# A change to a kernel

A Trainium2 kernel in raw Bass. Each change is traced through the code before it is run; then its result is given, and at the end why.

## The inputs

From the reference program:

~~~python
D_MODEL = 1024
BATCH = 1
SEQ = 1024
DEPTH = 1
DEC_BATCH = 1
DEC_SEQ = 256
PAST_LEN = 128
D_MIX = D_MODEL
HEAD_DIM = 64
D_ATTN = D_MIX // 2
N_HEADS = D_ATTN // HEAD_DIM
N_KV_HEADS = 2
Q_PER_KV = N_HEADS // N_KV_HEADS
D_KV = N_KV_HEADS * HEAD_DIM
D_CONV = D_MIX - D_ATTN
CONV_WIDTH = 31
CONV_PAD = CONV_WIDTH // 2
D_IN = D_ATTN + 2 * D_KV + 2 * D_CONV
N_EXPERTS = 16
CAPACITY_FACTOR = 2
D_EXPERT = D_MODEL
GRID_W = 64
ROPE_THETA = 10000.0
ROPE_AXIS_DIM = HEAD_DIM // 2
Q_BLOCK = 128
EPS = 1e-6
kernel_name = "hybrid_conformer_axialgqa_ec_moe_encoder"
_drawn_inputs = setup_inputs
def setup_inputs(seed: int = 0) -> dict:
    key = jax.random.key(seed)
    ks = jax.random.split(key, 24)
    f32 = jnp.float32
    nrm = lambda k, shape, sc: jax.random.normal(k, shape, f32) * sc
    D = D_MODEL
    return {
        "x_prompt": nrm(ks[0], (BATCH, SEQ, D), 1.0),
        "x_sample": nrm(ks[1], (DEC_BATCH, DEC_SEQ, D), 1.0),
        "c_prompt": nrm(ks[2], (BATCH, D), 1.0),
        "c_sample": nrm(ks[3], (DEC_BATCH, D), 1.0),
        "ada_w": nrm(ks[4], (DEPTH, D, 6 * D), 0.5 * D ** -0.5),
        "ada_b": nrm(ks[5], (DEPTH, 6 * D), 0.02),
        "norm_mix": 1.0 + nrm(ks[6], (DEPTH, D), 0.05),
        "w_in": nrm(ks[7], (DEPTH, D, D_IN), D ** -0.5),
        "q_norm": 1.0 + nrm(ks[8], (DEPTH, HEAD_DIM), 0.05),
        "k_norm": 1.0 + nrm(ks[9], (DEPTH, HEAD_DIM), 0.05),
        "conv_w": nrm(ks[10], (DEPTH, CONV_WIDTH, 1, D_CONV), CONV_WIDTH ** -0.5),
        "conv_b": nrm(ks[11], (DEPTH, D_CONV), 0.02),
        "conv_ln_g": 1.0 + nrm(ks[12], (DEPTH, D_CONV), 0.05),
        "conv_ln_b": nrm(ks[13], (DEPTH, D_CONV), 0.02),
        "w_out": nrm(ks[14], (DEPTH, D_MIX, D), D_MIX ** -0.5),
        "norm_ffn": 1.0 + nrm(ks[15], (DEPTH, D), 0.05),
        "w_router": nrm(ks[16], (DEPTH, D, N_EXPERTS), D ** -0.5),
        "w_gate": nrm(ks[17], (DEPTH, N_EXPERTS, D, D_EXPERT), D ** -0.5),
        "w_up": nrm(ks[18], (DEPTH, N_EXPERTS, D, D_EXPERT), D ** -0.5),
        "w_down": nrm(ks[19], (DEPTH, N_EXPERTS, D_EXPERT, D), D_EXPERT ** -0.5),
    }
def setup_inputs(seed=0):
    import zlib
    import numpy as np
    out = dict(_drawn_inputs(seed))
    spreads = {}
    factors = {'ada_b': 3.94,
     'norm_mix': 6.786,
     'q_norm': 8.0,
     'k_norm': 8.0,
     'conv_b': 8.0,
     'conv_ln_g': 7.046,
     'conv_ln_b': 8.0,
     'norm_ffn': 5.212}
    for name, (base, spread) in spreads.items():
        noise = np.random.default_rng([zlib.crc32(name.encode()), seed]).standard_normal(out[name].shape)
        drawn = base * np.exp(spread * noise) if base else spread * noise
        out[name] = __import__('jax').numpy.asarray(drawn.astype(out[name].dtype))
    for name, factor in factors.items():
        out[name] = (out[name] * factor).astype(out[name].dtype)
    return out
~~~

## The kernel

This version passes the check below. Parts that the changes do not touch are left out, as marked.

~~~python
from contextlib import ExitStack
import numpy as np
import concourse.bass as bass
from concourse import mybir
F32 = mybir.dt.float32
F32R = mybir.dt.float32r
U32 = mybir.dt.uint32
ACT = mybir.ActivationFunctionType
ALU = mybir.AluOpType
AX = mybir.AxisListType
P = 128
D = 1024
KC = D // P
SP_TOK, SS_TOK = 1024, 256
TOK = SP_TOK + SS_TOK
NT = TOK // P
NPAIR = NT // 2
HD = 64
NH = 8
NKV = 2
QPK = NH // NKV
DA = NH * HD
DKV = NKV * HD
DC = D - DA
CC = DC // P
TAPS = 31
PAD = TAPS // 2
D_IN = DA + 2 * DKV + 2 * DC
NQKV = DA + 2 * DKV
NE = 16
CAP_P = 2 * SP_TOK // NE
CAP_S = 2 * SS_TOK // NE
CAP = CAP_P + CAP_S
EPS = 1e-6
LOWEST = -1.0
A_PROMPT = PAD
A_SAMPLE = PAD + SP_TOK + 2 * PAD
A_LEN = A_SAMPLE + SS_TOK + PAD
A_ROW = A_LEN + 4
C_SAMPLE = SP_TOK + 2 * PAD
FIRST = 3 * P
SPANS = ((C_SAMPLE, SS_TOK), (0, FIRST), (FIRST, SP_TOK - FIRST))
PROMPT_TILES = SP_TOK // P
SHIFT1, SCALE1, GATE1, SHIFT2, SCALE2, GATE2 = (i * KC for i in range(6))
ADA_BLOCK = 512
STRIP = 32
ADA_SETS = ((SHIFT1, 4), (GATE1, 4), (SCALE2, 4))
ROW_C, ROW_NMIX, ROW_NFFN, ROW_CB, ROW_LG, ROW_LB, ROW_AB = 0, 16, 24, 32, 36, 40, 44
ROWS = ROW_AB + 48
def encoder_layer(nc, x_p, x_s, c_p, c_s, ada_w, ada_b, norm_mix, w_in, q_norm, k_norm, conv_w, conv_b,
                  ln_g, ln_b, w_out, norm_ffn, w_router, w_gate, w_up, w_down, rope_cos, rope_sin,
                  y_p, y_s):
    xn_p = nc.dram_tensor("xn_prompt", (SP_TOK, D), F32).ap()
    xn_s = nc.dram_tensor("xn_sample", (SS_TOK, D), F32).ap()
# ... lines 55 to 60 left out
    def put(name, shape, dt, offset):
        return nc.alloc_sbuf_tensor_at(name, shape, dt, offset=offset)
    def keep(name, shape, dt=F32):
        n = int(np.prod(shape[1:])) * 4
        t = put(name, shape, dt, at["small"])
        at["small"] += (n + 31) // 32 * 32
        assert at["small"] <= Z1
        return t
# ... lines 69 to 146 left out
    HALF = SP_TOK // 2
    HT = HALF // P
    LOW2 = 32
    RANKED = LOW2 + NE
    FILLED = 2 * LOW2
    JOINT = FILLED + NE
    JOINT_FROM = (CAP_P - CAP_S) // 8
# ... lines 154 to 165 left out
    NPH = 3
    STREAM = NPH * KC
    RING = STREAM // 2
# ... lines 169 to 191 left out
    with ExitStack() as ctx:
        two = [ctx.enter_context(nc.psum_tensor(f"banks{2 * i}", [P, 2, 512], F32)) for i in range(4)]
        def bank(k):
            return two[k // 2][:, k % 2, :]
        def sem(name):
            return ctx.enter_context(nc.semaphore(name))
# ... lines 198 to 318 left out
        hid_hi_ready = sem("hid_hi_ready")
        hid_lo_ready = sem("hid_lo_ready")
        sil_s_ready = sem("sil_s_ready")
        hid_s_ready = sem("hid_s_ready")
# ... lines 323 to 336 left out
        def order(key, uses):
            turn_at[key] = n_turns[0]
            n_turns[0] += uses
# ... lines 340 to 348 left out
        ON_ACT = 2 * NPAIR - 3
        def turn_bank(p, i):
            return (0, 1, 4, 5)[i] if p == 0 else (turn_at["x", p] + i) % 2
        def group(p):
            return 1 if p == NPAIR - 1 else 0
        def pair(p):
            return (p + NPAIR - 1) % NPAIR
        def tile(q):
            return 2 * pair(q // 2) + q % 2
        def x_rows(p):
            src = x_s[0] if group(p) else x_p[0, 2 * P * p:2 * P * (p + 1), :]
            return src.rearrange("(a q) d -> q a d", q=P)
        def a_cols(p):
            return A_SAMPLE if group(p) else A_PROMPT + 2 * P * p
        def attention_phases():
            n = 0
            prompt, sample = (0, SP_TOK // P), (SP_TOK // P, SS_TOK // P)
            for j, (t0, nt) in ((0, prompt), (0, sample), (1, sample), (1, prompt)):
                yield j, t0, nt, n
                n += nt
        phases = list(attention_phases())
        STEPS = sum(ph[2] for ph in phases)
        HEADS_ALL = STEPS * QPK
        steps = [(j, t0 + l, t0, nt, l) for j, t0, nt, _ in phases for l in range(nt)]
        assert len(steps) == STEPS
        def mixed_by(q):
            return (phases[3][3] + q if q < PROMPT_TILES else phases[2][3] + q - PROMPT_TILES) + 1
        STAT_BANK = (((3, 0, SS_TOK),), ((6, 0, FIRST),), ((4, 0, 512), (5, 512, SP_TOK - FIRST)))
        def tile_parts(t_mix, t_c, q):
            s = 0 if q >= PROMPT_TILES else 1 if q < FIRST // P else 2
            o = P * (q - (PROMPT_TILES, 0, FIRST // P)[s])
            return t_mix[:, :, P * q:P * (q + 1)], t_c[s][:, :, o:o + P]
# ... lines 381 to 384 left out
            def ada_cols(s):
                c, n = ADA_SETS[s]
                return slice(P * c, P * c + ADA_BLOCK * n)
# ... lines 388 to 443 left out
            def load_down(e, before=None):
                for i in range(KC // 2):
                    if before is not None:
                        sp.wait_ge(chunk_used, before + 2 * KC + 2 * i + 2)
                    pair = slice(2 * i, 2 * i + 2)
                    sp.dma_start(raw[2][:, pair, :], down_view[e, :, pair, :]).then_inc(raw_loaded[4 + i // 2], 16)
# ... lines 450 to 487 left out
        def _(pool):
# ... lines 489 to 561 left out
            y_s_strips = y_s[0].rearrange("t (j c) -> (t j) c", j=4)
            def expert(e, more):
                if more:
                    pool.wait_ge(xs_turned, e + 1)
                    pool.wait_ge(x_turned, 2 * e + 2)
                    fetch(e + 1, 4 * e + 4)
                pool.tensor_copy(i_now[:, 2:3], i_top_p[:, bass.ds(e, 1)]).then_inc(idx_copied, 1)
                pool.tensor_copy(i_now[:, 3:4], i_row_s[:, bass.ds(e, 1)]).then_inc(idx_copied, 1)
                pool.wait_ge(idx_copied, 4 * e + (6 if more else 4))
                pool.wait_ge(y_s_ready, e + 1)
                pool.sem_inc(pool_steps, 1)
# ... lines 573 to 584 left out
        def _(act):
# ... lines 586 to 639 left out
            def sigmoid(p, i):
                n = CC * p + i
                act.wait_ge(u_ready, n + 1)
                if n >= 2:
                    act.wait_ge(u_gated, n - 1)
                act.activation(sig[:, n % 2, :], bank(2 + n % 2)[:, 256:512], ACT.Sigmoid).then_inc(sig_ready, 1)
# ... lines 646 to 678 left out
            def squares(s):
                for c in range(CC):
                    act.wait_ge(centred, CC * s + c + 1)
                    act.activation(sq_c[s][:, c, :], c_t[s][:, c, :], ACT.Square).then_inc(squared, 1)
            def root(s):
                act.wait_ge(var_ready, s + 1)
                for b, c0, c1 in STAT_BANK[s]:
                    last = act.activation(rt_c[s][:, c0:c1], bank(b)[:, 0:c1 - c0], ACT.Sqrt, scale=1.0 / DC, bias=eps_col[:, :])
                last.then_inc(root_ready, 1)
            def silu_span(s):
                for c in range(CC):
                    act.wait_ge(scaled, CC * s + c + 1)
                    act.activation(c_t[s][:, c, :], c_t[s][:, c, :], ACT.Silu, scale=cols[:, ROW_LG + c:ROW_LG + c + 1],
                                   bias=cols[:, ROW_LB + c:ROW_LB + c + 1]).then_inc(conv_out, 1)
            def gate_row_out(n):
                act.wait_ge(gate_rows_ready, n + 1)
                act.activation(gate1_row[:, n // 2, 512 * (n % 2):512 * (n % 2) + 512], bank(4 + n % 2), ACT.Copy).then_inc(gate_rows_copied, 1)
# ... lines 696 to 706 left out
            def exponent(n, h, nk):
                act.wait_ge(max_ready, n + 1)
                if n >= 2 * QPK:
                    act.wait_ge(sums_inverted, n // QPK - 1)
                act.activation(probs[:, h % 2, 0:P * nk], two[h % 2][:, :, :].rearrange("p b n -> p (b n)")[:, 0:P * nk], ACT.Exp,
                               bias=negmax[:, h:h + 1], accum_out=sums[:, n // QPK % 2, h:h + 1]).then_inc(probs_ready, 1)
# ... lines 713 to 720 left out
            def inv_rows_out(s):
                act.wait_ge(inv_spread, s + 1)
                if s:
                    act.wait_ge(mixed, s)
                act.activation(inv_rows[:, :, :], bank(6 + s % 2)[:, 256:256 + 2 * P].rearrange("p (c q) -> p c q", c=2), ACT.Copy).then_inc(inv_rows_copied, 1)
            def high_weights(k):
                act.wait_ge(w_out_loaded, 16)
                act.wait_ge(scores_ready, HEADS_ALL)
                act.activation(w_hi[:, k, :], w_out_sb[:, k, :], ACT.Copy).then_inc(w_hi_ready, 1)
# ... lines 730 to 769 left out
            def xn_out(q):
                act.wait_ge(x1_recip, q + 1)
                act.activation(xn2[:, q % 2, :], x1[:, q % 2, :], ACT.Copy, scale=rs_x[:, q:q + 1]).then_inc(xn2_late, 1)
# ... lines 773 to 780 left out
            def logits_out(p):
                act.wait_ge(logits_ready, p + 1)
                act.activation(logits_t[:, 2 * P * p:2 * P * (p + 1)], bank(6)[:, 0:2 * P], ACT.Copy).then_inc(logits_copied, 1)
# ... lines 784 to 795 left out
            def exp_logits(g, v):
                act.wait_ge(router_shifted, g + 1)
                act.activation(v, v, ACT.Exp).then_inc(router_exp, 1)
# ... lines 799 to 812 left out
            def split_high(e, c):
                ph, k = c // KC, c % KC
                act.wait_ge(raw_loaded[c // 4], (32 if ph == 2 else 64) * (e + 1))
                act.wait_ge(chunk_used, STREAM * e + c + 1)
                act.activation(high[c % RING][:, :], raw[ph][:, k, :], ACT.Copy).then_inc(hi_ready, 1)
            def silu_strips(e, h):
                act.wait_ge(strips_done, STREAM * e + KC * (h + 1))
                act.activation(sil_s[2 * CAP_S:4 * CAP_S, h, :], bank(6)[0:2 * CAP_S, 256 * h:256 * h + 256], ACT.Silu).then_inc(sil_s_ready, 1)
            def silu_rows(e, h):
                act.wait_ge(chunk_used, RING + STREAM * e + KC * (h + 1))
                act.activation(hid[:, 512 * h:512 * h + 512], bank(2 * h), ACT.Silu).then_inc(sil_ready, 1)
            def hid_high(e, h):
                act.wait_ge(hid_turned, 2 * e + h + 1)
                act.activation(hid_hi[:, 4 * h:4 * h + 4, :], bank(7).rearrange("p (k q) -> p k q", k=4), ACT.Copy).then_inc(hid_hi_ready, 1)
            def strips_hid(e):
                act.wait_ge(hs_turned, e + 1)
                act.activation(hs_t[:, :, :], bank(7)[:, 0:KC * CAP_S].rearrange("p (k q) -> p k q", k=KC), ACT.Copy).then_inc(hs_copied, 1)
            def strips_x(e):
                act.wait_ge(xs_turned, e + 1)
                for k in range(KC):
                    last = act.activation(xs_t[:, k, :], bank(7)[:, CAP_S * k:CAP_S * (k + 1)], ACT.Identity,
                                          scale=a2[:, k, 1:2], bias=mod[:, SHIFT2 + k, 1:2])
                last.then_inc(xs_scaled, 1)
            def x_high(e, h):
                act.wait_ge(x_scaled, 2 * e + h + 1)
                act.activation(x_hi[:, 4 * h:4 * h + 4, :], x_full[:, 4 * h:4 * h + 4, :], ACT.Copy).then_inc(x_hi_ready, 1)
# ... lines 839 to 849 left out
            silu_strips(0, 0)
            def expert(e, more):
                for c in range(8, 14):
                    split_high(e, c)
# ... lines 854 to 863 left out
                split_high(e, 20)
                if more:
                    strips_x(e + 1)
                split_high(e, 21)
# ... lines 868 to 870 left out
                split_high(e, 23)
                if more:
                    x_high(e + 1, 0)
                    x_high(e + 1, 1)
# ... lines 875 to 883 left out
        def _(pe):
# ... lines 885 to 908 left out
            def mod_turn(s, out):
                r = STRIP * ADA_SETS[s][1]
                pe.wait_ge(rows_copied, s + 1)
                for i in range(4):
                    last = pe.transpose(bank(out)[:, P * i:P * i + r], mod_rows[0:r, P * i:P * (i + 1)], ident[0:r, 0:r])
                last.then_inc(rows_turned, 1)
# ... lines 915 to 996 left out
            def turn_last_q():
                for a in range(2):
                    for i in range(3):
                        turn_q(NPAIR - 1, a, i)
                pe.wait_ge(qkv_copied, 2 * NT)
            def mean(s):
                for c in range(CC):
                    pe.wait_ge(conv_done[s], CC * (TAPS - 1) + c + 1)
                    for b, c0, c1 in STAT_BANK[s]:
                        last = pe.matmul(bank(b)[:, 0:c1 - c0], ones[:, :], c_t[s][:, c, c0:c1], start=(c == 0), stop=(c == CC - 1))
                last.then_inc(mean_ready, 1)
            def variance(s):
                pe.wait_ge(squared, CC * (s + 1))
                for c in range(CC):
                    for b, c0, c1 in STAT_BANK[s]:
                        last = pe.matmul(bank(b)[:, 0:c1 - c0], ones[:, :], sq_c[s][:, c, c0:c1], start=(c == 0), stop=(c == CC - 1))
                last.then_inc(var_ready, 1)
            def mod_row(out, row, c, n):
                return pe.matmul(out, ident[:, row:row + 1].to_broadcast([P, out.shape[0]]), mod_rows[:, c:c + n], start=True, stop=True)
            def gate_row(n):
                g, half = n // 2, n % 2
                if n >= 2:
                    pe.wait_ge(gate_rows_copied, n - 1)
                mod_row(bank(4 + n % 2), STRIP * half + g, 0, 512).then_inc(gate_rows_ready, 1)
# ... lines 1021 to 1113 left out
                        last = pe.matmul(two[q % 2][:, half, :], s, w[:, k, 512 * half:512 * half + 512],
                                         start=(k == 0 and i == 0), stop=(k == KC - 1 and i == 2))
                if half == 1 and k1 == KC:
                    last.then_inc(mix_ready, 1)
            def turn_x1(p):
                pe.wait_ge(x1_ready, 2 * p + 2)
                for i in range(4):
                    n = 4 * p + i
                    if n >= 2:
                        pe.wait_ge(t2_free[n % 2], n // 2)
                    for c in range(2):
                        for a in range(2):
                            last = pe.transpose(bank(4 + n % 2)[:, 256 * c + P * a:256 * c + P * (a + 1)],
                                                x1[:, a, P * (2 * i + c):P * (2 * i + c + 1)], ident[:, :])
                    last.then_inc(t2_ready[n % 2], 1)
            def route(p):
                for b in range(2):
                    pe.wait_ge(t2_free[b], 2 * p + 2)
                if p:
                    pe.wait_ge(logits_copied, p)
                scaled_router = router if group(p) else router_p
                for k in range(KC):
                    j = k % 4
                    last = pe.matmul(bank(6)[STRIP * j:STRIP * (j + 1), 0:2 * P], scaled_router[:, k, :], h2_t[:, k, :],
                                     start=(k < 4), stop=(k >= KC - 4))
                last.then_inc(logits_ready, 1)
            def turn_logits(p):
                pe.wait_ge(logits_copied, p + 1)
                for t in range(2 * p, 2 * p + 2):
                    i = 2 * (t % HT) + t // HT if t < 2 * HT else t
                    last = pe.matmul(bank(7)[:, NE * i:NE * (i + 1)], logits_t[:, P * t:P * (t + 1)], pick[:, :], start=True, stop=True)
                return last
            pe.wait_ge(w_lo_ready, KC)
            pe.wait_ge(mixed, STEPS)
            pe.wait_ge(router_loaded, 16)
            pe.wait_ge(pick_made, 3)
            def make_bias():
                pe.wait_ge(router_split, 4)
                for k in range(KC):
                    last = pe.matmul(bank(7)[:, NE * NT:NE * (NT + 2)], ones[:, :], router_b[:, k, :, :].rearrange("p g e -> p (g e)"),
                                     start=(k == 0), stop=(k == KC - 1))
                last.then_inc(bias_made, 1)
            for p in range(NPAIR - 1):
                project_out(2 * p, 0)
                if p:
                    pe.wait_ge(root_ready, 3)
                    turn_x1(p - 1)
                project_out(2 * p, 1)
                if p == 1:
                    make_bias()
                if p:
                    route(p - 1)
                project_out(2 * p + 1, 0)
                if p:
                    turn_logits(p - 1)
                project_out(2 * p + 1, 1)
            project_out(2 * NPAIR - 2, 0, 0, 6)
            turn_x1(NPAIR - 2)
            project_out(2 * NPAIR - 2, 0, 6, KC)
            route(NPAIR - 2)
            project_out(2 * NPAIR - 2, 1, 0, 2)
            turn_logits(NPAIR - 2).then_inc(logits_turned, 1)
            project_out(2 * NPAIR - 2, 1, 2, KC)
            pe.wait_ge(aff_ready, 1)
            pe.wait_ge(padding_made, 1)
            for i in range(HT):
                last = pe.transpose(bank(6)[0:FILLED, P * i:P * (i + 1)], aff_h[:, i, :, :].rearrange("p h e -> p (h e)"), ident[:, :])
            last.then_inc(aff_turned, 1)
            project_out(2 * NPAIR - 1, 0)
            project_out(2 * NPAIR - 1, 1)
            pe.sem_inc(chunk_used, RING)
            pe.wait_ge(mix_gated, NT - 1)
            for h in range(2):
                mod_row(bank(h), STRIP * (2 + h), 0, 512).then_inc(gate2_made, 1)
            turn_x1(NPAIR - 1)
            pe.wait_ge(aff_copied, 1)
            route(NPAIR - 1)
            turn_logits(NPAIR - 1).then_inc(logits_turned, 1)
            pe.wait_ge(mix_gated, NT)
            for j in range(4):
                last = mod_row(bank(3)[STRIP * j:STRIP * (j + 1), 0:256], STRIP * (2 + j // 2) + 1, 256 * (j % 2), 256)
            last.then_inc(gate2_made, 1)
            pe.wait_ge(aff_ready, 2)
            for t in range(SP_TOK // P, NT):
                o = 256 + P * (t - SP_TOK // P)
                last = pe.transpose(bank(7)[0:NE, o:o + P], aff_r[:, t - SP_TOK // P, :], ident[:, :])
            last.then_inc(aff_turned, 1)
            pe.wait_ge(gate2_ready, 3)
            pe.wait_ge(top_float, 2)
            for i in range(2):
                last = pe.transpose(bank(0)[:, NE * i:NE * (i + 1)], top_s4[:, i, :, :].rearrange("e j q -> e (j q)"), ident[0:NE, 0:NE])
            last.then_inc(top_turned, 1)
            pe.wait_ge(top_float, 4)
            for i in range(2):
                last = pe.transpose(bank(1)[:, RANKED * i:RANKED * (i + 1)], top_p[0:RANKED, i, :], ident[0:RANKED, 0:RANKED])
            last.then_inc(top_turned, 1)
            pe.wait_ge(top_copied, 1)
            pe.wait_ge(flip_made, 2)
            pe.matmul(bank(4)[:, 0:2 * NE], flip[:, :], top_sb[:, :, LOW2:RANKED], start=True, stop=True).then_inc(top_flipped, 1)
            def chunk(e, c, s_hi_k, s_lo_k, b):
                ph, k = c // KC, c % KC
                w_high, w_low = high[c % RING], low[ph][:, k, :]
                pe.wait_ge(hi_ready, STREAM * e + c + 1)
                for h in range(2):
                    half = slice(512 * h, 512 * h + 512)
                    pe.matmul(bank(b + h), s_hi_k, w_high[:, half], start=(k == 0), stop=False)
                    pe.matmul(bank(b + h), s_lo_k, w_high[:, half], start=False, stop=False)
                pe.wait_ge(lo_ready, STREAM * e + c + 1)
                for h in range(2):
                    half = slice(512 * h, 512 * h + 512)
                    last = pe.matmul(bank(b + h), s_hi_k, w_low[:, half], start=False, stop=(k == KC - 1))
                last.then_inc(chunk_used, 1)
            def gate_up(e, h, k):
                chunk(e, KC * h + k, x_hi[:, k, :], x_lo[:, k, :], 2 * h)
            def down(e, k):
                chunk(e, 2 * KC + k, hid_hi[:, k, :], hid_lo[:, k, :], 4)
            def strips(e, ph):
                o = 256 if ph == 1 else 0
                for k in range(KC):
                    c = KC * ph + k
                    if ph < 2:
                        s = xs_t[:, k, :]
                    else:
                        s = hs_t[:, 4 * (k // 4) + 2 * (k % 2) + k % 4 // 2, :]
                    if k % 4 == 0:
                        pe.wait_ge(raw_loaded[c // 4], (32 if ph == 2 else 64) * (e + 1))
                    for j in range(4):
                        last = pe.matmul(bank(6)[STRIP * j:STRIP * (j + 1), o:o + 256], s, raw[ph][:, k, 256 * j:256 * j + 256],
                                         start=(k == 0), stop=(k == KC - 1))
                    last.then_inc(strips_done, 1)
            def turn_hid(e, h):
                pe.wait_ge(hid_ready, 2 * e + h + 1)
                for i in range(4):
                    last = pe.transpose(bank(7)[:, P * i:P * (i + 1)], hid[:, P * (4 * h + i):P * (4 * h + i + 1)], ident[:, :])
                last.then_inc(hid_turned, 1)
            def turn_strips(e):
                pe.wait_ge(hid_s_ready, 2 * e + 2)
                pe.wait_ge(hid_lo_ready, 2 * e + 1)
                pe.sem_inc(pe_steps, 1)
                for h in range(2):
                    for i in range(2):
                        n = 2 * h + i
                        last = pe.transpose(bank(7)[:, 2 * CAP_S * n:2 * CAP_S * (n + 1)], hid_s[:, h, P * i:P * (i + 1)],
                                            ident[0:2 * CAP_S, 0:2 * CAP_S])
                last.then_inc(hs_turned, 1)
            def turn_xs(e):
                pe.wait_ge(gathered_s, 16 * e + 16)
                pe.sem_inc(pe_steps, 1)
                for k in range(KC):
                    last = pe.transpose(bank(7)[:, CAP_S * k:CAP_S * (k + 1)], xg_s[:, P * k:P * (k + 1)], ident[0:CAP_S, 0:CAP_S])
                last.then_inc(xs_turned, 1)
            def turn_x_rows(e):
                pe.wait_ge(gathered_p, 16 * e + 16)
                for h in range(2):
                    for i in range(4):
                        k = 4 * h + i
                        last = pe.transpose(bank(h)[:, P * i:P * (i + 1)], xg_p[:, P * k:P * (k + 1)], ident[:, :])
                    last.then_inc(x_turned, 1)
            def expert(e, more):
                pe.wait_ge(x_lo_ready, 2 * e + 2)
                for k in range(4):
                    gate_up(e, 0, k)
                pe.wait_ge(hid_s_ready, 2 * e + 1)
                strips(e, 1)
                for k in range(4, KC):
                    gate_up(e, 0, k)
                gate_up(e, 1, 0)
                gate_up(e, 1, 1)
                turn_hid(e, 0)
                gate_up(e, 1, 2)
                gate_up(e, 1, 3)
                turn_strips(e)
                gate_up(e, 1, 4)
                pe.wait_ge(hs_copied, e + 1)
                strips(e, 2)
                gate_up(e, 1, 5)
                if more:
                    turn_xs(e + 1)
                gate_up(e, 1, 6)
                gate_up(e, 1, 7)
                pe.wait_ge(y_p_ready, e + 1)
                down(e, 0)
                if more:
                    pe.wait_ge(xs_scaled, e + 2)
                down(e, 1)
                turn_hid(e, 1)
                if more:
                    turn_x_rows(e + 1)
                down(e, 2)
                down(e, 3)
                pe.wait_ge(hid_lo_ready, 2 * e + 2)
                if more:
                    pe.wait_ge(y_s_ready, e + 1)
                    strips(e + 1, 0)
                for k in range(4, KC):
                    down(e, k)
            turn_xs(0)
            turn_x_rows(0)
            pe.wait_ge(xs_scaled, 1)
            strips(0, 0)
            with pe.Fori(0, NE - 1) as e:
                expert(e, True)
            expert(NE - 1, False)
        @block.vector
        def _(dve):
            dve.wait_ge(cols_turned, 1)
            dve.tensor_copy(cols[:, :], bank(0)[:, 0:ROWS]).then_inc(cols_ready, 1)
            dve.tensor_copy(taps[:, :, :], bank(0)[:, 128:128 + CC * TAPS].rearrange("p (c t) -> p c t", c=CC)).then_inc(cols_ready, 1)
            def make_tables():
                dve.wait_ge(gains_loaded, 64)
                dve.tensor_scalar(gains[:, 0, :], gains[:, 0, :], HD ** -0.5, None, ALU.mult).then_inc(gains_scaled, 1)
                dve.wait_ge(gains_scaled, 1)
                dve.tensor_scalar(ngains[:, :, :], gains[:, :, :], -1.0, None, ALU.mult).then_inc(gains_scaled, 1)
                dve.wait_ge(gains_scaled, 2)
                for g in range(2):
                    gain = gains[:, g, :].rearrange("p (i b) -> p i b", b=2)
                    ngain = ngains[:, g, :].rearrange("p (i b) -> p i b", b=2)
                    out_c = rope_c[:, :, g, :].rearrange("p t (i b) -> p t i b", b=2)
                    out_s = rope_s[:, :, g, :].rearrange("p t (i b) -> p t i b", b=2)
                    def over_tiles(v):
                        return v.unsqueeze(1).to_broadcast([P, 8, HD // 2])
                    for b in range(2):
                        dve.tensor_tensor(out_c[:, :, :, b], cos_sb[:, :, :], over_tiles(gain[:, :, b]), ALU.mult).then_inc(tables_ready, 1)
                    dve.tensor_tensor(out_s[:, :, :, 0], sin_sb[:, :, :], over_tiles(ngain[:, :, 1]), ALU.mult).then_inc(tables_ready, 1)
                    dve.tensor_tensor(out_s[:, :, :, 1], sin_sb[:, :, :], over_tiles(gain[:, :, 0]), ALU.mult).then_inc(tables_ready, 1)
            def norm_x(p):
                dve.wait_ge(x_root, p + 1)
                dve.reciprocal(rs_x[:, 0:2], rt_x[:, 0:2]).then_inc(x_recip, 1)
                dve.wait_ge(x_recip, p + 1)
                for a in range(2):
                    dve.tensor_scalar(x_in[:, a, :], x_in[:, a, :], rs_x[:, a:a + 1], None, ALU.mult).then_inc(x_normed, 1)
            norm_x(0)
            dve.wait_ge(rows_turned, 1)
            dve.wait_ge(cols_ready, 2)
            def mod_cols(s, turned=7):
                c0, nb = ADA_SETS[s]
                for j in range(nb):
                    c = c0 + 4 * j
                    bias = cols[:, ROW_AB + c:ROW_AB + c + 4].unsqueeze(2).to_broadcast([P, 4, 2])
                    turn = bank(turned).rearrange("p (i r) -> p i r", i=4)[:, :, STRIP * j:STRIP * j + 2]
                    last = dve.tensor_tensor(mod[:, c:c + 4, :], turn, bias, ALU.add)
                last.then_inc(mod_ready, 1)
            mod_cols(0)
            dve.wait_ge(mod_ready, 1)
            def scale_of(out, norm_row, scale_col):
                gain = cols[:, norm_row:norm_row + KC].unsqueeze(2).to_broadcast([P, KC, 2])
                dve.scalar_tensor_tensor(out=out[:, :, :], in0=mod[:, scale_col:scale_col + KC, :], scalar=1.0, in1=gain,
                                         op0=ALU.add, op1=ALU.mult).then_inc(scale_ready, 1)
            scale_of(a1, ROW_NMIX, SCALE1)
            dve.wait_ge(scale_ready, 1)
            def x_out(p, i):
                g = group(pair(p))
                n = turn_at["x", p] + i
                dve.wait_ge(t_ready[n % 2], n // 2 + 1)
                for c in range(2):
                    k = 2 * i + c
                    last = dve.tensor_scalar(h_t[:, (p + 1) % 2, k, :], bank(turn_bank(p, i))[:, 256 * c:256 * (c + 1)], a1[:, k, g:g + 1],
                                             mod[:, SHIFT1 + k, g:g + 1], ALU.mult, ALU.add)
                last.then_inc(t_free[n % 2], 1)
            def low_out(p, a, i):
                t = tile(2 * p + a)
                n = turn_at["q", p, a] + i
                dve.wait_ge(high_ready, 3 * (2 * p + a) + i + 1)
                if i < 2:
                    src = bank(n % 2)[0:HD, :].rearrange("d (h q) -> d h q", h=4)
                    last = dve.tensor_tensor(q_st[HD:P, t, 4 * i:4 * i + 4, :], src,
                                             q_st[0:HD, t, 4 * i:4 * i + 4, :].bitcast(F32), ALU.subtract)
                else:
                    src = bank(n % 2)[0:HD, 0:NKV * P].rearrange("d (j q) -> d j q", j=NKV)
                    for lo in (0, HD):
                        last = dve.tensor_tensor(k_lo[lo:lo + HD, :, P * t:P * (t + 1)], src,
                                                 k_hi[0:HD, :, P * t:P * (t + 1)].bitcast(F32), ALU.subtract)
                last.then_inc(t_free[n % 2], 1)
            def qk_norm(q):
                a = q % 2
                dve.wait_ge(sq_ready, q + 1)
                dve.tensor_reduce(ss_q[:, a, :], sq[:, :, :], AX.X, ALU.add).then_inc(sq_summed, 1)
                dve.wait_ge(q_root, q + 1)
                dve.reciprocal(rs_q[:, a, :], rt_q[:, a, :]).then_inc(q_recip, 1)
                dve.wait_ge(q_recip, q + 1)
                dve.tensor_tensor(qk[a][:, :, :], qk[a][:, :, :], rs_q[:, a, :].unsqueeze(2).to_broadcast([P, 10, HD]),
                                  ALU.mult).then_inc(q_normed, 1)
                dve.wait_ge(q_normed, q + 1)
                for g, h0, nh in ((0, 0, NH), (1, NH, NKV)):
                    tab = rope_c[:, tile(q) % 8, g:g + 1, :].to_broadcast([P, nh, HD])
                    dve.tensor_tensor(rot1[:, h0:h0 + nh, :], qk[a][:, h0:h0 + nh, :], tab, ALU.mult).then_inc(rot1_ready, 1)
                dve.wait_ge(rot1_ready, 2 * q + 2)
                dve.wait_ge(rot2_ready, q + 1)
                dve.tensor_tensor(qk[a][:, :, :], rot1[:, :, :], rot2[:, :, :], ALU.add).then_inc(rotated, 1)
            def gate_u(p, i):
                n = CC * p + i
                dve.wait_ge(sig_ready, n + 1)
                dve.tensor_tensor(a_t[:, i, a_cols(pair(p)):a_cols(pair(p)) + 2 * P], bank(2 + n % 2)[:, 0:256], sig[:, n % 2, :],
                                  ALU.mult).then_inc(u_gated, 1)
            def tap(s, c, k):
                o, n = SPANS[s]
                if isinstance(k, int) and k == 0:
                    dve.tensor_scalar(c_t[s][:, c, :], a_t[:, c, o:o + n], taps[:, c, 0:1], cols[:, ROW_CB + c:ROW_CB + c + 1],
                                      ALU.mult, ALU.add).then_inc(conv_done[s], 1)
                else:
                    dve.wait_ge(conv_done[s], k * CC + (c + 1 - CC))
                    dve.scalar_tensor_tensor(out=c_t[s][:, c, :], in0=a_t[:, c, bass.ds(k + o, n)], scalar=taps[:, c, bass.ds(k, 1)],
                                             in1=c_t[s][:, c, :], op0=ALU.mult, op1=ALU.add).then_inc(conv_done[s], 1)
            def some_taps(s, first, last):
                for i in range(first, last):
                    tap(s, i % CC, i // CC)
            BESIDE = 40
            S_TAPS, A_TAPS = ((0, 0), (0, 70), (70, 124), (124, 124), (124, 124)), ((0, 0), (0, 0), (0, 12), (12, 68), (68, 124))
            def beside(p, first, last):
                if p:
                    todo = [(0, i) for i in range(*S_TAPS[p])] + [(1, i) for i in range(*A_TAPS[p])]
                    n = len(todo)
                    for s, i in todo[n * first // BESIDE:n * last // BESIDE]:
                        tap(s, i % CC, i // CC)
            x_out(0, 1)
            x_out(0, 3)
            for p in range(NPAIR):
                if 0 < p < NPAIR - 1:
                    norm_x(p + 1)
                if p == 1:
                    dve.wait_ge(fills_made, 5)
                gate_u(p, 0)
                beside(p, 0, 4)
                if p:
                    low_out(p - 1, 0, 0)
                    low_out(p - 1, 0, 1)
                beside(p, 4, 6)
                gate_u(p, 1)
                if p:
                    low_out(p - 1, 0, 2)
                beside(p, 6, 10)
                if p:
                    low_out(p - 1, 1, 0)
                    low_out(p - 1, 1, 1)
                beside(p, 10, 12)
                gate_u(p, 2)
                if p:
                    low_out(p - 1, 1, 2)
                beside(p, 12, 16)
                if p == 0:
                    norm_x(1)
                if p + 1 < NPAIR:
                    x_out(p + 1, 1)
                beside(p, 16, 20)
                gate_u(p, 3)
                if p + 1 < NPAIR:
                    x_out(p + 1, 3)
                beside(p, 20, 35)
                if p == 0:
                    make_tables()
                qk_norm(2 * p)
                beside(p, 35, BESIDE)
                qk_norm(2 * p + 1)
            for a in range(2):
                for i in range(3):
                    low_out(NPAIR - 1, a, i)
            def centre(s):
                dve.wait_ge(mean_ready, s + 1)
                for c in range(CC):
                    for b, c0, c1 in STAT_BANK[s]:
                        last = dve.scalar_tensor_tensor(out=c_t[s][:, c, c0:c1], in0=bank(b)[:, 0:c1 - c0], scalar=-1.0 / DC,
                                                        in1=c_t[s][:, c, c0:c1], op0=ALU.mult, op1=ALU.add)
                    last.then_inc(centred, 1)
            def scale_span(s):
                dve.wait_ge(root_ready, s + 1)
                dve.reciprocal(rs_c[s][:, :], rt_c[s][:, :]).then_inc(inv_ready, 1)
                dve.wait_ge(inv_ready, s + 1)
                dve.wait_ge(squared, CC * (s + 1))
                for c in range(CC):
                    dve.tensor_tensor(c_t[s][:, c, :], c_t[s][:, c, :], rs_c[s][:, :], ALU.mult).then_inc(scaled, 1)
# ... lines 1484 to 1487 left out
            AHEAD = 5
# ... lines 1489 to 1496 left out
            def maximum(n, h, nk):
                dve.wait_ge(scores_ready, n + 1)
                dve.tensor_reduce(negmax[:, h:h + 1], two[h % 2][:, :, :].rearrange("p b n -> p (b n)")[:, 0:P * nk], AX.X,
                                  ALU.max, negate=True).then_inc(max_ready, 1)
            def low_weights(k):
                dve.wait_ge(w_hi_ready, k + 1)
                dve.tensor_tensor(w_lo[:, k, :], w_out_sb[:, k, :], w_hi[:, k, :].bitcast(F32), ALU.subtract).then_inc(w_lo_ready, 1)
            def tile_low(q):
                dve.wait_ge(s_hi_ready, q + 1)
                attn, conv = tile_parts(mix_t, c_t, q)
                attn_lo, conv_lo = tile_parts(mix_lo, c_lo, q)
                dve.tensor_tensor(attn_lo, attn, s_hi[:, q % 2, 0:CC, :].bitcast(F32), ALU.subtract)
                dve.tensor_tensor(conv_lo, conv, s_hi[:, q % 2, CC:KC, :].bitcast(F32), ALU.subtract).then_inc(s_lo_ready, 1)
            def invert(s):
                dve.wait_ge(probs_ready, QPK * (s + 1))
                if s >= 2:
                    dve.wait_ge(inv_spread, s - 1)
                dve.reciprocal(inv[:, s % 2, :], sums[:, s % 2, :]).then_inc(sums_inverted, 1)
# ... lines 1515 to 1520 left out
            def maximum_of(n):
                if n < HEADS_ALL:
                    maximum(n, n % QPK, steps[n // QPK][3])
            LATE = CC * (TAPS - AHEAD)
            PROMPT_STEPS = NKV * PROMPT_TILES
# ... lines 1526 to 1533 left out
                def step_taps(m):
                    if t0 == 0:
                        first, last = (LATE * (3 * (PROMPT_TILES * j + l) + i) // (3 * PROMPT_STEPS) for i in (m, m + 1))
                        some_taps(2, CC * AHEAD + first, CC * AHEAD + last)
# ... lines 1538 to 1568 left out
            def recip_x1(q):
                dve.wait_ge(x1_root, q + 1)
                dve.reciprocal(rs_x[:, q:q + 1], rt_x[:, q:q + 1]).then_inc(x1_recip, 1)
            def norm_x1(q):
                recip_x1(q)
                dve.wait_ge(x1_recip, q + 1)
                dve.tensor_scalar(xn2[:, q % 2, :], x1[:, q % 2, :], rs_x[:, q:q + 1], None, ALU.mult).then_inc(xn2_ready, 1)
# ... lines 1576 to 1579 left out
                    dve.tensor_tensor(router_b[:, :, g, :], router[:, :, 0:NE], shift.to_broadcast([P, KC, NE]), ALU.mult).then_inc(router_split, 1)
                dve.tensor_tensor(router_p[:, :, :], router[:, :, :], a2[:, :, 0:1].to_broadcast([P, KC, STRIP]), ALU.mult).then_inc(router_split, 1)
                dve.wait_ge(router_split, 3)
                dve.tensor_tensor(router[:, :, :], router[:, :, :], a2[:, :, 1:2].to_broadcast([P, KC, STRIP]), ALU.mult).then_inc(router_split, 1)
            def h2_out(p):
                if p:
                    dve.wait_ge(logits_ready, p)
                for i in range(1, 4, 2):
                    n = 4 * p + i
                    dve.wait_ge(t2_ready[n % 2], n // 2 + 1)
                    dve.tensor_copy(h2_t[:, 2 * i:2 * i + 2, :], bank(4 + n % 2).rearrange("p (c q) -> p c q", c=2)).then_inc(t2_free[n % 2], 1)
            scale_span(2)
            dve.wait_ge(gate_rows_copied, 4)
            dve.wait_ge(scale_ready, 2)
            gate_mix(0)
            tile_low(2)
            split_router()
            norm_x1(0)
            for p in range(NPAIR - 1):
                gate_mix(2 * p + 1)
                tile_low(2 * p + 3)
                h2_out(p)
                if p < NPAIR - 2:
                    norm_x1(2 * p + 1)
                    gate_mix(2 * p + 2)
                    tile_low(2 * p + 4)
                    norm_x1(2 * p + 2)
            recip_x1(2 * NPAIR - 3)
            def shift_logits(g, lg, v, m, rs):
                bias = bank(7)[:, NE * (NT + g):NE * (NT + g + 1)]
                for _ in v.shape[1:-1]:
                    bias = bias.unsqueeze(1)
                dve.wait_ge(logits_turned, g + 1)
                dve.wait_ge(x1_recip, (2 * NPAIR - 2, 2 * NPAIR)[g])
                dve.tensor_tensor(v, lg, rs.unsqueeze(len(rs.shape)).to_broadcast(list(v.shape)), ALU.mult).then_inc(router_logits, 1)
                dve.wait_ge(bias_made, 1)
                dve.wait_ge(router_logits, 3 * g + 1)
                dve.tensor_tensor(v, v, bias.to_broadcast(list(v.shape)), ALU.add).then_inc(router_logits, 1)
                dve.wait_ge(router_logits, 3 * g + 2)
                dve.tensor_reduce(m, v, AX.X, ALU.max).then_inc(router_logits, 1)
                dve.wait_ge(router_logits, 3 * g + 3)
                dve.tensor_tensor(v, v, m.unsqueeze(len(m.shape)).to_broadcast(list(v.shape)), ALU.subtract).then_inc(router_shifted, 1)
            def affinities(g, v, m, inv):
                dve.wait_ge(router_exp, g + 1)
                dve.tensor_reduce(m, v, AX.X, ALU.add).then_inc(router_sum, 1)
                dve.wait_ge(router_sum, g + 1)
                dve.reciprocal(inv, m).then_inc(router_inv, 1)
                dve.wait_ge(router_inv, g + 1)
                dve.tensor_tensor(v, v, inv.unsqueeze(len(inv.shape)).to_broadcast(list(v.shape)), ALU.mult).then_inc(aff_ready, 1)
            def top_eight(r):
                n = JOINT if r >= JOINT_FROM else RANKED
                eight = top_p[0:n, 0, 8 * r:8 * r + 8]
                if r:
                    dve.wait_ge(top_p_step, 3 * r)
                dve.max(eight, aff_p[0:n, :]).then_inc(top_p_step, 1)
                dve.wait_ge(top_p_step, 3 * r + 1)
                dve.max_index(idx_p[0:n, 8 * r:8 * r + 8], eight, aff_p[0:n, :]).then_inc(top_p_step, 1)
                if r < CAP_P // 8 - 1:
                    dve.wait_ge(top_p_step, 3 * r + 2)
                    dve.match_replace(aff_p[0:n, :], eight, aff_p[0:n, :], LOWEST).then_inc(top_p_step, 1)
            TP = SP_TOK // P
            prompt_rows = [smx[:, i, 0:TP].rearrange("p (s h) -> p s h", h=2) for i in range(3)]
            sample_rows = [smx[:, i, TP:NT] for i in range(3)]
            prompt_aff, sample_aff = aff_h[:, :, 0:3:2, :], aff_r[:, :, :]
            shift_logits(0, bank(7)[:, 0:NE * TP].rearrange("p (s h e) -> p s h e", h=2, e=NE), prompt_aff, prompt_rows[0],
                         rs_x[:, 0:TP].rearrange("p (h s) -> p s h", h=2))
            affinities(0, prompt_aff, prompt_rows[1], prompt_rows[2])
            dve.wait_ge(aff_turned, 1)
            dve.tensor_copy(aff_p[0:FILLED, :], bank(6)[0:FILLED, :]).then_inc(aff_copied, 1)
            dve.wait_ge(aff_copied, 1)
            for r in range(CAP_P // 8):
                if r == JOINT_FROM:
                    dve.wait_ge(padding_made, 2)
                    dve.wait_ge(aff_copied, 2)
                top_eight(r)
                if r == 0:
                    gate_mix(2 * NPAIR - 2)
                if r == 4:
                    recip_x1(2 * NPAIR - 2)
                if r == 5:
                    gate_mix(2 * NPAIR - 1)
                if r == 9:
                    recip_x1(2 * NPAIR - 1)
                    shift_logits(1, bank(7)[:, NE * TP:NE * NT].rearrange("p (t e) -> p t e", e=NE), sample_aff, sample_rows[0],
                                 rs_x[:, TP:NT])
                if r == 10:
                    affinities(1, sample_aff, sample_rows[1], sample_rows[2])
                if r == 11:
                    dve.wait_ge(aff_turned, 2)
                    dve.tensor_copy(aff_p[FILLED:JOINT, 0:SS_TOK], bank(7)[0:NE, 256:256 + SS_TOK]).then_inc(aff_copied, 1)
            dve.wait_ge(top_p_step, 3 * (CAP_P // 8) - 1)
            top_s = top_p[FILLED:JOINT, 0, CAP_P - CAP_S:CAP_P]
            idx_s = idx_p[FILLED:JOINT, CAP_P - CAP_S:CAP_P]
            dve.tensor_copy(top_s4[:, 0, :, :], top_s.unsqueeze(1).to_broadcast([NE, 4, CAP_S])).then_inc(top_float, 1)
            dve.tensor_copy(top_s4[:, 1, :, :], idx_s.unsqueeze(1).to_broadcast([NE, 4, CAP_S])).then_inc(top_float, 1)
            dve.tensor_copy(top_p[0:RANKED, 1, :], idx_p[0:RANKED, :]).then_inc(top_float, 2)
            dve.wait_ge(top_turned, 1)
            dve.tensor_copy(g_top_s[:, 0:NE], bank(0)[:, 0:NE]).then_inc(top_ready, 1)
            dve.wait_ge(strip_no_made, 4)
            dve.tensor_scalar(i_row_s[:, :], bank(0)[:, NE:2 * NE], 4.0, strip_no[:, 0:1], ALU.mult, ALU.add).then_inc(top_ready, 1)
            dve.tensor_copy(i_top_s[0:CAP_S, 0:NE], bank(0)[0:CAP_S, NE:2 * NE]).then_inc(top_ready, 1)
            dve.wait_ge(top_turned, 2)
            dve.tensor_copy(top_sb[:, :, :], bank(1)[:, 0:2 * RANKED].rearrange("p (i e) -> p i e", i=2)).then_inc(top_copied, 1)
            dve.wait_ge(top_copied, 1)
            dve.wait_ge(top_flipped, 1)
            second = bank(4)[:, 0:2 * NE].rearrange("p (i e) -> p i e", i=2)
            dve.tensor_tensor(from_low[:, :], top_sb[:, 0, 0:NE], second[:, 0, :], ALU.is_ge).then_inc(idx_chosen, 1)
            dve.scalar_tensor_tensor(out=idx_step[:, :], in0=top_sb[:, 1, 0:NE], scalar=float(-HALF), in1=second[:, 1, :],
                                     op0=ALU.add, op1=ALU.subtract).then_inc(idx_chosen, 1)
            dve.tensor_tensor(g_top_p[:, 0:NE], top_sb[:, 0, 0:NE], second[:, 0, :], ALU.max).then_inc(top_ready, 1)
            dve.wait_ge(idx_chosen, 2)
            dve.tensor_tensor(idx_step[:, :], idx_step[:, :], from_low[:, :], ALU.mult).then_inc(idx_chosen, 1)
            dve.wait_ge(idx_chosen, 3)
            dve.scalar_tensor_tensor(out=i_top_p[:, 0:NE], in0=second[:, 1, :], scalar=float(HALF), in1=idx_step[:, :],
                                     op0=ALU.add, op1=ALU.add).then_inc(top_ready, 1)
            def split_low(e, c):
                ph, k = c // KC, c % KC
                dve.wait_ge(hi_ready, STREAM * e + c + 1)
                dve.wait_ge(strips_done, STREAM * e + c + 1)
                dve.tensor_tensor(low[ph][:, k, :], raw[ph][:, k, :], high[c % RING][:, :].bitcast(F32), ALU.subtract).then_inc(lo_ready, 1)
            def x_scale(e):
                for h in range(2):
                    dve.wait_ge(x_turned, 2 * e + h + 1)
                    for i in range(4):
                        k = 4 * h + i
                        last = dve.tensor_scalar(x_full[:, k, :], bank(h)[:, P * i:P * (i + 1)], a2[:, k, 0:1], mod[:, SHIFT2 + k, 0:1],
                                                 ALU.mult, ALU.add)
                    last.then_inc(x_scaled, 1)
            def x_low(e):
                for h in range(2):
                    dve.wait_ge(x_hi_ready, 2 * e + h + 1)
                    rows = slice(4 * h, 4 * h + 4)
                    dve.tensor_tensor(x_lo[:, rows, :], x_full[:, rows, :], x_hi[:, rows, :].bitcast(F32), ALU.subtract).then_inc(x_lo_ready, 1)
            def up_strips(e, h):
                dve.wait_ge(sil_s_ready, 2 * e + h + 1)
                dve.tensor_tensor(hid_s[:, h, :], sil_s[2 * CAP_S:4 * CAP_S, h, :], bank(6)[2 * CAP_S:4 * CAP_S, 256 * h:256 * h + 256],
                                  ALU.mult).then_inc(hid_s_ready, 1)
            def up_rows(e, h):
                dve.wait_ge(sil_ready, 2 * e + h + 1)
                half = slice(512 * h, 512 * h + 512)
                dve.tensor_tensor(hid[:, half], hid[:, half], bank(2 * h + 1), ALU.mult).then_inc(hid_ready, 1)
            def hid_low(e, h):
                dve.wait_ge(hid_hi_ready, 2 * e + h + 1)
                rows = slice(4 * h, 4 * h + 4)
                dve.tensor_tensor(hid_lo[:, rows, :], bank(7).rearrange("p (k q) -> p k q", k=4), hid_hi[:, rows, :].bitcast(F32),
                                  ALU.subtract).then_inc(hid_lo_ready, 1)
            def y_strips(e):
                dve.wait_ge(ye_free, e + 1)
                dve.wait_ge(strips_done, STREAM * e + STREAM)
                dve.scalar_tensor_tensor(out=ye_s[:, :], in0=bank(6)[:, 0:256], scalar=g_top_s[:, bass.ds(e, 1)], in1=gate2_s[:, :],
                                         op0=ALU.mult, op1=ALU.mult).then_inc(y_s_ready, 1)
            def y_rows(e):
                dve.wait_ge(chunk_used, RING + STREAM * e + STREAM)
                for h in range(2):
                    half = slice(512 * h, 512 * h + 512)
                    last = dve.scalar_tensor_tensor(out=ye_p[:, half], in0=bank(4 + h), scalar=g_top_p[:, bass.ds(e, 1)],
                                                    in1=gate2_p[:, half], op0=ALU.mult, op1=ALU.mult)
                last.then_inc(y_p_ready, 1)
            def expert(e, more):
                for c in range(4, KC):
                    split_low(e, c)
                up_strips(e, 1)
                split_low(e, 8)
                split_low(e, 9)
                up_rows(e, 0)
                split_low(e, 10)
                split_low(e, 11)
                hid_low(e, 0)
                for c in range(12, 16):
                    split_low(e, c)
                y_strips(e)
                split_low(e, 16)
                split_low(e, 17)
                up_rows(e, 1)
                split_low(e, 18)
                hid_low(e, 1)
                split_low(e, 19)
                if more:
                    x_scale(e + 1)
                    x_low(e + 1)
                for c in range(20, 24):
                    split_low(e, c)
                if more:
                    up_strips(e + 1, 0)
                    for c in range(4):
                        split_low(e + 1, c)
                y_rows(e)
            dve.sem_inc(y_p_ready, 1)
            dve.wait_ge(gate2_ready, 3)
            x_scale(0)
            x_low(0)
            up_strips(0, 0)
            for c in range(4):
                split_low(0, c)
            with dve.Fori(0, NE - 1) as e:
                expert(e, True)
            expert(NE - 1, False)
def rope_tables():
    pos = np.arange(SP_TOK)
    inv = (10000.0 ** (-np.arange(0, HD // 2, 2, dtype=np.float32) / np.float32(HD // 2))).astype(np.float32)
    row = (pos // 64).astype(np.float32)
    col = (pos % 64).astype(np.float32)
    ang = np.concatenate([row[:, None] * inv, col[:, None] * inv], axis=-1)
    return np.cos(ang).astype(np.float32), np.sin(ang).astype(np.float32)
_INS = ["x_prompt", "x_sample", "c_prompt", "c_sample", "ada_w", "ada_b", "norm_mix", "w_in", "q_norm", "k_norm",
        "conv_w", "conv_b", "conv_ln_g", "conv_ln_b", "w_out", "norm_ffn", "w_router", "w_gate", "w_up", "w_down"]
def kernel(**inputs):
    import concourse.bacc as bacc
    from concourse.bass_utils import run_bass_kernel_spmd
    nc = bacc.Bacc("TRN2", target_bir_lowering=False, num_devices=1)
    arrays, args = {}, []
    for name in _INS:
        arrays[f"in_{name}"] = np.ascontiguousarray(inputs[name])
    arrays["in_rope_cos"], arrays["in_rope_sin"] = rope_tables()
    for name, a in arrays.items():
        args.append(nc.dram_tensor(name, a.shape, mybir.dt.from_np(a.dtype), kind="ExternalInput").ap())
    for name, shape in (("out_prompt", (1, SP_TOK, D)), ("out_sample", (1, SS_TOK, D))):
        args.append(nc.dram_tensor(name, shape, F32, kind="ExternalOutput").ap())
    encoder_layer(nc, *args)
    r = run_bass_kernel_spmd(nc, [arrays], core_ids=[0])
    return r.results[0]["out_prompt"], r.results[0]["out_sample"]
~~~

## The check

Each version is built for the chip and then run in the instruction-level simulator with its race detector on. The run must end, and the outputs must be finite and agree with the reference within bounds. A version can fail by a data race, a semaphore race, a deadlock, NaN or inf, wrong values, a read of memory that it has not written, or a refusal by the build. The simulator fills memory that was never written with NaN and refuses most reads of bytes that still belong to an earlier tile.

## Change 1, to the kernel above

~~~diff
--- before.py
+++ after.py
@@ -1286,9 +1286,9 @@
                 gate_up(e, 1, 4)
                 pe.wait_ge(hs_copied, e + 1)
                 strips(e, 2)
-                gate_up(e, 1, 5)
                 if more:
                     turn_xs(e + 1)
+                gate_up(e, 1, 5)
                 gate_up(e, 1, 6)
                 gate_up(e, 1, 7)
                 pe.wait_ge(y_p_ready, e + 1)
@@ -1296,15 +1296,14 @@
                 if more:
                     pe.wait_ge(xs_scaled, e + 2)
                 down(e, 1)
+                down(e, 2)
+                down(e, 3)
                 turn_hid(e, 1)
                 if more:
                     turn_x_rows(e + 1)
-                down(e, 2)
-                down(e, 3)
-                pe.wait_ge(hid_lo_ready, 2 * e + 2)
-                if more:
                     pe.wait_ge(y_s_ready, e + 1)
                     strips(e + 1, 0)
+                pe.wait_ge(hid_lo_ready, 2 * e + 2)
                 for k in range(4, KC):
                     down(e, k)
             turn_xs(0)
@@ -1752,8 +1751,8 @@
                 split_low(e, 17)
                 up_rows(e, 1)
                 split_low(e, 18)
+                split_low(e, 19)
                 hid_low(e, 1)
-                split_low(e, 19)
                 if more:
                     x_scale(e + 1)
                     x_low(e + 1)
~~~

### Trace

1. Hunks in order.
 - PE `expert`: `turn_xs(e + 1)` moves ahead of `gate_up(e, 1, 5)` (bank 7, `xg_s`, `gathered_s`, `pe_steps`, `xs_turned`; chunk 13 in banks 2 and 3).
 - PE: `down(e, 2)` and `down(e, 3)` (chunks 18, 19, banks 4 and 5) move ahead of `turn_hid(e, 1)` (bank 7) and `turn_x_rows(e + 1)` (banks 0 and 1). `strips(e + 1, 0)` (bank 6) moves ahead of the wait on `hid_lo_ready`.
 - DVE: `split_low(e, 19)` moves ahead of `hid_low(e, 1)`.

2. Is bank 7 free at the earlier `turn_xs`? It writes columns 0..255. The previous contents come from `turn_strips(e)`, read by `strips_hid`, which increments `hs_copied`. PE still executes `pe.wait_ge(hs_copied, e + 1)` before `strips(e, 2)`. The older reader `hid_low(e, 0)` is covered by `hid_lo_ready >= 2e+1` in `turn_strips`. Bank 7 is free.

3. Can `gathered_s >= 16(e+2)` depend on chunk 13? At e=0 Pool waits for `xs_turned >= 1` and `x_turned >= 2`, both given by the prologue turns, and then calls `fetch(1, 4)`. At e=7 it needs 8 and 16, given inside PE trip 6; at e=14, 15 and 30, from trip 13. The wait on `y_s_ready` comes after the fetch. The body of `fetch` is left out; the printed call has no need of chunk 13. The last expert has `more` false and skips this.

4. Does `xs_t` get overwritten early? `strips_x(e+1)` writes it after `xs_turned >= e+2`. Its readers are `strips(e, 0)` and `strips(e, 1)`, both issued on PE before `turn_xs`, and the Trainium skill (the TensorE page) states that matmuls start and complete in program order. The increment on the last transpose covers them. `strips(e, 2)` reads `hs_t`.

5. Would `down(e, 2)` and `down(e, 3)` wait on something now behind them? For e=0, chunk 18 needs `hi_ready >= 19` and `lo_ready >= 19`; chunk 19 needs 20 of both. DVE runs `split_low` 18 and then 19 before `hid_low(e, 1)`, so `lo_ready` reaches 20 with no need of `turn_hid(e, 1)`. With the old DVE order this would have been a cycle; the third hunk opens it. At e=15 the counts are 379 and 380, in the same order.

6. Does ACT reach `split_high(e, 19)` before `hid_high(e, 1)`? The ACT lines around it are partly left out. The printed part places `split_high(e, 20)` and then `strips_x(e + 1)`. The unchanged PE code waits `xs_scaled >= e+2` before `down(e, 1)`, so before either version's `turn_hid(e, 1)`. A `hid_high(e, 1)` ahead of `strips_x` would lock the passing version as well, since it needs `hid_turned >= 2e+2`. Hence it stands after `split_high(e, 20)`, and the unconditional lines have the same place for e=15. `hi_ready >= 24e+20` is reachable.

7. Ring slots: `split_high(e, 19)` waits `chunk_used >= 24e+20`. With the 12 added at the start, that means eight chunks of e done, 0..7, freeing slot 7. Chunk 20 needs chunk 8. Neither needs the moved turn.

8. Are the operands of `down` 2 and 3 complete? They read `hid_hi[:, 2..3]` and `hid_lo[:, 2..3]`, which are half 0. `hid_lo_ready >= 2e+1` was waited in `turn_strips`. Half 1 occupies 4..7, read from `down(e, 4)`, after `pe.wait_ge(hid_lo_ready, 2 * e + 2)`, still present.

9. Bank 7 at `turn_hid(e, 1)`: the reader is `strips_x(e+1)`, closed by `xs_scaled >= e+2`. For e=15 the reader is `strips_hid`, closed by `hs_copied`. Its result goes to `hid_high` and `hid_low`; the next writer is `turn_hid(e+1, 0)`, behind the `hid_lo_ready` wait.

10. Banks 0 and 1 at `turn_x_rows`: `silu_rows(e, 0)` and `up_rows(e, 0)` read them. `turn_hid(e, 0)` waited `hid_ready >= 2e+1`, which follows both reads.

11. Did `strips(e + 1, 0)` rely on the `hid_lo_ready` wait? It writes bank 6, while `hid_low` reads bank 7. The last reader of bank 6, `y_strips(e)`, is met by `y_s_ready >= e+1`. Its `xs_t` is covered by `xs_scaled`. Its `raw[0]` is covered by `raw_loaded[0]` and `[1]` at 64(e+2). `load_gate_up` is left out, but the same chunks through 19 precede this point in both orders, so gating by `chunk_used` sees the same count.

12. Can DVE and ACT still supply `hid_lo_ready >= 2e+2`? `turn_hid(e, 1)` precedes the strips on PE, so `hid_high` and `hid_low` can go. Then `x_scale(e+1)` finds `x_turned >= 2e+4`, and `up_strips(e+1, 0)` follows the strips. No cycle appears. `pe_steps` keeps its increment order; no wait on it is printed.

13. Weighing: no fault is found. The riskiest new access is `turn_xs(e + 1)` into bank 7 ahead of chunk 13, closed by `pe.wait_ge(hs_copied, e + 1)`. The riskiest wait is `lo_ready` for chunk 19, closed by the moved `split_low(e, 19)`. Operands and arithmetic are unchanged, so a pass is forecast, with the left-out ACT and load lines as the remaining doubt.

Verdict before the run: it passes the check (chance of passing: 92 in 100).

### Result

The version passed the check. It also gave the right result on a Trainium2 chip.

## Why change 1 passed

A near version deadlocked:

~~~text
DeadlockException: Deadlock detected!
simulate(): machine quiescent with 35 timeline(s) still parked — deadlock:
  core 0 I-2050: parked on SemWait { wait: SyncWait { sync_type: semaphore, id: 237, ant_name: Some("hid_turned"), wait_mode: sem_ge_reg, wait_value: None, wait_reg: Some("Activation_tmp_2047") }, receive_overhead_ns: 8 }
  core 0 I-426: parked on SemWait { wait: SyncWait { sync_type: semaphore, id: 233, ant_name: Some("chunk_used"), wait_mode: sem_ge_reg, wait_value: None, wait_reg: Some("SP_tmp_423") }, receive_overhead_ns: 0 }
[cut]
~~~

From that version to this one:

~~~diff
--- before.py
+++ after.py
@@ -1752,6 +1752,6 @@
                 up_rows(e, 1)
                 split_low(e, 18)
+                split_low(e, 19)
                 hid_low(e, 1)
-                split_low(e, 19)
                 if more:
                     x_scale(e + 1)
~~~

The easiest break was `down(e, 3)` standing ahead of `turn_hid(e, 1)` on PE. Chunk 19 executes `pe.wait_ge(lo_ready, STREAM * e + c + 1)`, at e=0 a wait for 20. That twentieth increment comes from `split_low(e, 19)`, now issued by DVE before `hid_low(e, 1)`.

In the near version `hid_low(e, 1)` came first. It waits for `hid_hi_ready >= 2e+2`, which needs `hid_high(e, 1)` on ACT. That waits for `hid_turned >= 2e+2`, given by `turn_hid(e, 1)`, queued on PE behind `down(e, 3)`. So PE, DVE and ACT wait in a ring. The message shows I-2050 parked on `hid_turned` with an Activation register, which matches the ACT link. I-426 on `chunk_used` with an SP register is likely a load starved behind the stopped chunks. The PE and DVE waits are in the cut part, so those links come from the code.

The deciding rule comes from the code: each wait must be met by an increment not queued behind it on its own engine or around a ring. Early chunk 19 touches no unfinished operand: `down(e, 3)` reads half 0 of `hid_hi` and `hid_lo`, covered by `pe.wait_ge(hid_lo_ready, 2 * e + 1)`. Half 1 is still guarded before `down(e, 4)`.

The trace in hindsight. The forecast was right. Step 5 decided it: it gave the counts 19 and 20, and said that the old DVE order "would have been a cycle", which the near version's deadlock bears out. Step 6 inferred the place of `hid_high(e, 1)` from left-out ACT lines; the pass settles that ACT reaches `split_high(e, 19)` in time. Steps 3 and 11 rested partly on the left-out `fetch` and `load_gate_up`; the pass shows no deadlock or race there in the simulator. The chip run gave the right result on its own account. Step 13 ranked the bank 7 write as the riskiest access but also named the `lo_ready` wait, the one the near run shows to matter.

To carry over. When matmul chunks move ahead of a transpose on PE, follow each chunk's `lo_ready` wait to its `split_low` on DVE and check that nothing queued before that split needs the transpose, through ACT included.
